# A change to a kernel

A Trainium2 kernel in raw Bass. Each change is traced through the code before it is run; then its result is given, and at the end why.

## The inputs

From the reference program:

~~~python
D_MODEL = 1024
BATCH = 1
SEQ = 512
DEPTH = 1
D_PLE = 256
HEAD_DIM = 64
ROPE_DIM = HEAD_DIM // 4
ROPE_THETA = 500000.0
N_HEADS_A = 8
N_HEADS_B = 8
WIDTH_A = N_HEADS_A * HEAD_DIM
WIDTH_B = N_HEADS_B * HEAD_DIM
N_IDX_HEADS = 8
IDX_DIM = 64
TOPK_MAX = 256
Q_BLOCK = 128
EPS = 1e-6
NEG = -1e30
SPLITS = (WIDTH_A, HEAD_DIM, HEAD_DIM, WIDTH_A,
          N_IDX_HEADS * IDX_DIM, IDX_DIM, N_IDX_HEADS,
          WIDTH_B, WIDTH_B, WIDTH_B, N_HEADS_B, WIDTH_B)
D_IN = sum(SPLITS)
ROPE_THETA_2 = 10000.0
BLOCK = 128
SWA_HEADS = 8
SWA_KV_HEADS = 2
SWA_GROUP = SWA_HEADS // SWA_KV_HEADS
WINDOW = 128
MLA_HEADS = 8
MLA_NOPE_DIM = 64
MLA_ROPE_DIM = 32
MLA_V_DIM = 64
MLA_QK_DIM = MLA_NOPE_DIM + MLA_ROPE_DIM
Q_LORA_RANK = 384
KV_LORA_RANK = 256
D_FF = -(-8 * D_MODEL // (3 * 256)) * 256
IN_WIDTH = int(sum(IN_SIZES))
IN_OFFSETS = [int(v) for v in np.cumsum(IN_SIZES)[:-1]]
_drawn_inputs = setup_inputs
def setup_inputs(seed=0):
    out = dict(first_inputs(seed))
    for name, value in second_inputs(seed + 1).items():
        if name != "x":
            out[name + "_2"] = value
    return out
def setup_inputs(seed=0):
    import zlib
    import numpy as np
    out = dict(_drawn_inputs(seed))
    spreads = {}
    factors = {'g_post': 4.427,
     'g_ple': 4.707,
     'mix_norm_g_2': 8.0,
     'swa_sinks_2': 182.463,
     'q_norm_g_2': 8.0,
     'kv_norm_g_2': 8.0,
     'ffn_norm_g_2': 5.708,
     'final_norm_g_2': 23.931}
    for name, (base, spread) in spreads.items():
        noise = np.random.default_rng([zlib.crc32(name.encode()), seed]).standard_normal(out[name].shape)
        drawn = base * np.exp(spread * noise) if base else spread * noise
        out[name] = __import__('jax').numpy.asarray(drawn.astype(out[name].dtype))
    for name, factor in factors.items():
        out[name] = (out[name] * factor).astype(out[name].dtype)
    return out
~~~

## The kernel

This version passes the check below. Parts that the changes do not touch are left out, as marked.

~~~python
from contextlib import ExitStack
import numpy as np
import concourse.bass as bass
from concourse import mybir
F32 = mybir.dt.float32
F32R = mybir.dt.float32r
BF16 = mybir.dt.bfloat16
ALU = mybir.AluOpType
ACT = mybir.ActivationFunctionType
P = 128
S = 512
NB = S // P
D = 1024
KD = D // P
DH = 64
H = 8
# ... lines 17 to 30 left out
SM_KI, SM_WI, SM_FB, SM_KA, SM_VA = 0, 64, 72, 80, 144
# ... lines 32 to 125 left out
        self.name, self.index = name, index
# ... lines 127 to 137 left out
NU = NB * H
# ... lines 139 to 156 left out
PT_W = NB * (NB + 1)
RING = 5
LAG_R, LAG_T, LAG_HI, LAG_LO, LAG_PV = 2, 4, 4, 5, 8
# ... lines 160 to 213 left out
def build(nc, dram, out):
    ctx = ExitStack()
    with ctx:
        def sb(name, shape, dt=F32):
            return ctx.enter_context(nc.sbuf_tensor(name, shape, dt))
        def sem(name):
            return ctx.enter_context(nc.semaphore(name))
        def place(name, offset, shape, dt=F32):
            with ExitStack() as st:
                if offset:
                    st.enter_context(nc.sbuf_tensor("below_" + name, [P, int(offset * 256)], F32))
                return st.enter_context(nc.sbuf_tensor(name, shape, dt))
        rT = sb("rT", [P, NB])
# ... lines 227 to 253 left out
        qiS = place("qiS", 40, [P, H, S], F32R)
# ... lines 255 to 272 stand in the diff
        qaS = place("qaS", 8, [P, H, S], F32R)
        gA, gB = place("gA", 115, [P, NB, S]), place("gB", 32, [P, NB, S])
        sgM = [place(f"sgM{i}", at, [P, NB, S]) for i, at in enumerate((123, 0, 8, 92))]
# ... lines 276 to 282 left out
        zH, zL = place("zH", 115, [P, NB, S], F32R), [place(f"zL{i}", at, [P, 2, S], F32R) for i, at in enumerate((16, 36))]
        z_hi1 = [t[:, j, :] for t in (zH, uH) for j in range(NB)]
        z_lo1 = [zL[j // 2][:, j % 2, :] for j in range(NB)] + [uL[:, j, :] for j in range(NB)]
        pT2 = place("pT2", 0, [P, 2, PT_W, P], F32R)
        tm2 = place("tm2", 16, [P, NB, S])
        sp2 = place("sp2", 24, [P, NB, H, P], F32R)
        sqS = place("sqS", 40, [P, H, S], F32R)
# ... lines 290 to 296 stand in the diff
        ql = place("ql", 92.5, [P, NB, QR])
        cqH, cqL = place("cqH", 28, [P, 3, S], F32R), place("cqL", 34, [P, 3, S], F32R)
        kvl = place("kvl", 88, [P, NB, KVR + MR])
# ... lines 300 to 306 stand in the diff
        sgN0, sgN1, sgN3 = place("sgN0", 115, [P, NB, S]), place("sgN1", 123, [P, NB, S]), place("sgN3", 28, [P, NB, S])
# ... lines 308 to 310 left out
        uH2, uL2 = place("uH2", 40, [P, KD, S], F32R), place("uL2", 56, [P, KD, S], F32R)
# ... lines 312 to 320 left out
        def tab(name):
            o, w = _C[name]
            return cst[:, o - P:o - P + w]
# ... lines 324 to 326 left out
        filled = [sem(f"filled{i}") for i in range(8)]
        emptied = [sem(f"emptied{i}") for i in range(8)]
        w_landed = [sem(f"w_landed{i}") for i in range(2)]
        w_hi_ready, w_lo_ready, w_used = sem("w_hi_ready"), sem("w_lo_ready"), sem("w_used")
        x_landed = [sem(f"x_landed{i}") for i in range(4)]
        gains_landed, cst_landed, small_landed, p_landed = sem("gains_landed"), sem("cst_landed"), sem("small_landed"), sem("p_landed")
        ones_ready, half_ready = sem("ones_ready"), sem("half_ready")
        sq_ready, sum_ready, rt_ready = sem("sq_ready"), sem("sum_ready"), sem("rt_ready")
        diag_ready = sem("diag_ready")
        a_hi_ready, a_lo_ready = sem("a_hi_ready"), sem("a_lo_ready")
        roped, kr_copied = sem("roped"), sem("kr_copied")
        logf_ready, cum_stored = sem("logf_ready"), sem("cum_stored")
        cum_landed = [sem(f"cum_landed{i}") for i in range(2)]
        lf_in, lf_ln = sem("lf_in"), sem("lf_ln")
        scored, idx_done, chosen = sem("scored"), sem("idx_done"), sem("chosen")
        qb_scaled = sem("qb_scaled")
        biased, exped = sem("biased"), sem("exped")
        u_mul, u_hi_ready, u_lo_ready = sem("u_mul"), sem("u_hi_ready"), sem("u_lo_ready")
        gate_ready = sem("gate_ready")
        split_hi, split_lo, v_lo_ready = sem("split_hi"), sem("split_lo"), sem("v_lo_ready")
        row_inv, scaled, sinked, p_hi = sem("row_inv"), sem("scaled"), sem("sinked"), sem("p_hi")
        pair_hi_ready, pair_lo_ready = sem("pair_hi_ready"), sem("pair_lo_ready")
        head_landed = [sem(f"head_landed{i}") for i in range(2)]
        mla_hi_ready, mla_lo_ready = sem("mla_hi_ready"), sem("mla_lo_ready")
        x_back, x_stored = sem("x_back"), sem("x_stored")
        sg_ready, z_ready = sem("sg_ready"), sem("z_ready")
        p_hi_ready, p_lo_ready = sem("p_hi_ready"), sem("p_lo_ready")
        x_new, y_ready = sem("x_new"), sem("y_ready")
        ql_sq, ql_r, ql_scaled = sem("ql_sq"), sem("ql_r"), sem("ql_scaled")
        c_hi_ready, c_lo_ready = sem("c_hi_ready"), sem("c_lo_ready")
        mk_ready = sem("mk_ready")
# ... lines 358 to 363 stand in the diff
            return ((tQ, tK)[part][:, :], (qbT, kbT)[part][:, 0, :], (tQ, tK)[part][:, :], (qbT, kbT)[part][:, 1, :])[j].bitcast(F32R)
        def pair_lo(part, j):
            return (qbT, kbT)[part][:, j, :].bitcast(F32R)
        def att_done(name):
            b, n = USE[name + ".o"][H - 1]
            return emptied[b], n + 1
# ... lines 370 to 372 left out
        def wait_emptied(eng, stage, i):
            b, n = USE[stage][i]
            eng.wait_ge(emptied[b], n + 1)
        def bank_of(stage, i):
            return bank[USE[stage][i][0]]
        def empties(ins, stage, i):
            ins.then_inc(emptied[USE[stage][i][0]], 1)
# ... lines 380 to 391 left out
        def p_views(a, i, pt, part):
            h, b = a.units[i]
            at = [p_place(a, h, kb, b) for kb in p_order(a, h, b)]
# ... lines 395 to 409 left out
        def _(sp_):
            sp_.dma_start(gv[:], dram["gains"]).then_inc(gains_landed, 16)
            xv = dram["xT"].rearrange("(k p) t -> p k t", p=P)
            def load(c):
# ... lines 414 to 418 left out
                for arr, r0, c0, w, off in ps:
                    src = dram[arr][0, r0:r0 + per * P, c0:c0 + w].rearrange("(k p) n -> p k n", p=P)
                    sp_.dma_start(v[:, :, off:off + w], src).then_inc(w_landed[c % 2], 16)
            def load_cum(h):
                sp_.dma_start(cB[:, h % 2, :], cum_dram[h:h + 1, :].broadcast_to([P, S])).then_inc(cum_landed[h % 2], 16)
            def stack_head(h):
# ... lines 425 to 427 left out
                hi, lo = ([f(p, h // 2)[r, :] for p in range(2)] for f in (pair_hi, pair_lo))
# ... lines 429 to 477 left out
        def _(pool):
# ... lines 479 to 493 left out
            def lo_quarter(c, q):
                n = CHUNKS[c][0] * CHUNKS[c][1] // 4
                at = slice(q * n, q * n + n)
                if q == 0:
                    pool.wait_ge(w_hi_ready, c + 1)
                ins = pool.tensor_tensor(out=w_lo[:, c % 2, at], in0=w_raw[:, c % 2, at],
# ... lines 500 to 519 left out
            def split_pair(j):
                for p, t in enumerate((qbT, kbT)):
                    pool.wait_ge(pair_hi_ready, 2 * j + p + 1)
                    pool.tensor_tensor(out=pair_lo(p, j), in0=t[:, j, :], in1=pair_hi(p, j).bitcast(F32),
                                       op=ALU.subtract).then_inc(pair_lo_ready, 1)
            def split_head(h):
                for p, (t, m_) in enumerate(((mqT, mQ), (mkT, mK))):
                    pool.wait_ge(mla_hi_ready, 2 * h + p + 1)
                    pool.tensor_tensor(out=m_[0:MQK, h % 2, 1, :], in0=t[0:MQK, h, :],
                                       in1=m_[0:MQK, h % 2, 0, :].bitcast(F32), op=ALU.subtract).then_inc(mla_lo_ready, 1)
# ... lines 530 to 545 left out
        def _(act):
            nxt = [0]
            def hi_through(c_end):
                for c in range(nxt[0], min(c_end + 1, len(CHUNKS))):
# ... lines 550 to 553 left out
                    act.activation(w_hi[:, c % 2, 0:n], w_raw[:, c % 2, 0:n], ACT.Copy).then_inc(w_hi_ready, 1)
# ... lines 555 to 558 left out
            def evac(stage, i, dst, src=None, scale=1.0):
                wait_filled(act, stage, i)
                src = bank_of(stage, i)[:] if src is None else src
                empties(act.activation(dst, src, ACT.Copy, scale=scale), stage, i)
            def square(n, j, src):
# ... lines 564 to 566 left out
                act.activation(sq[:, j % 2, :], src, ACT.Square).then_inc(sq_ready, 1)
# ... lines 568 to 571 left out
            def hi_half(c, q):
                n = CHUNKS[c][0] * CHUNKS[c][1] // 2
                at = slice(q * n, q * n + n)
# ... lines 575 to 584 left out
                act.activation(t, t, ACT.Silu).then_inc(gate_ready, 1)
            def gate_sigmoid(block, q):
# ... lines 587 to 601 stand in the diff
                            wait_filled(act, name + ".o", u // NB - 2)
                        wait_filled(act, name + ".t", u)
                        act.activation(p_views(a, u, pt, 0), t_view(a, u), ACT.Copy).then_inc(p_hi, 1)
                    if 0 <= i < NU:
                        h, b = a.units[i]
                        k0, k1 = a.keys(b)
                        s = sc_[:, i % RING, 0:(k1 - k0) * P]
                        act.wait_ge(biased, a.index * NU + i + 1)
                        act.activation(s, s, ACT.Exp, bias=nbias[:, i:i + 1], scale=scale,
                                       accum_out=sums[:, i:i + 1]).then_inc(exped, 1)
                        if name == "swa":
                            act.activation(rsum[:, i:i + 1], snk[:, 0, h:h + 1], ACT.Exp,
                                           bias=nbias[:, i:i + 1]).then_inc(sinked, 1)
                    for n, at in enumerate(SIDE_SPLIT[name]):
                        if at <= i < at + 2:
                            hi_half(UNITS[SIDE[name][1]][0] + n, i - at)
                    if name == "dsa" and i > NU:
                        silu((i - NU - 1) // NB, (i - NU - 1) % NB)
                    if name == "mla" and i > NU:
                        gate_sigmoid(2, i - NU - 1)
                    if SIDE_NEXT <= i < SIDE_NEXT + 2:
                        hi_half(UNITS[SIDE[name][1]][0] + 2, i - SIDE_NEXT)
            def split_high(tm_, st, n_roped):
                act.wait_ge(roped, n_roped)
# ... lines 626 to 631 stand in the diff
            act.wait_ge(gains_landed, 16)
            for j in range(KD):
                act.wait_ge(x_landed[j // 2], 16)
                act.activation(aH[:, j, :], xT[:, j, :], ACT.Copy, scale=gv[:, GV["pre"] + j:GV["pre"] + j + 1]).then_inc(a_hi_ready, 1)
# ... lines 636 to 651 left out
            hi_through(UNITS["sm"][0] + UNITS["sm"][1] + 1)
# ... lines 653 to 655 left out
                evac("qb", j, qbT[:, j, :])
            act.wait_ge(roped, 3)
# ... lines 658 to 664 stand in the diff
                if i >= RING:
                    act.wait_ge(idx_done, i - RING + 1)
                wait_filled(act, "idx", i)
                empties(act.activation(sp[:, i % RING, 0:nk], bank_of("idx", i)[:, 0:nk], ACT.Relu), "idx", i)
            ahead("kb")
            evac("cum", 0, cT[:, :], src=bank_of("cum", 0)[0:H, :], scale=-8.0)
            for j in range(NB):
                evac("kb", j, kbT[:, j, :])
# ... lines 673 to 681 stand in the diff
            split_high(tmA, spA, 4)
            hi_through(UNITS["m0"][0])
# ... lines 684 to 690 stand in the diff
                if i == 3:
                    hi_through(UNITS["m2"][0] + 1)
# ... lines 693 to 702 left out
            def sums_high(base, y, z_hi, next_y, next_w):
                for t in range(KD):
# ... lines 705 to 709 left out
                    act.activation(z_hi[t], y[:, t, :], ACT.Copy).then_inc(u_hi_ready, 1)
            sums_high(0, yA, z_hi1, "yb1", "wo0")
            for j in range(2):
                act.wait_ge(p_landed, 16)
                act.activation(pH[:, j, :], pr[:, j, :], ACT.Copy).then_inc(p_hi_ready, 1)
# ... lines 715 to 727 left out
            for j in range(KD):
                act.wait_ge(x_new, j + 1)
                act.activation(aH[:, j, :], xT[:, j, :], ACT.Copy).then_inc(a_hi_ready, 1)
# ... lines 731 to 750 left out
            for j in range(KD):
                act.wait_ge(x_new, 8 + j + 1)
                act.activation(aH[:, j, :], xT[:, j, :], ACT.Copy, scale=gv[:, GV["mix"] + j:GV["mix"] + j + 1]).then_inc(a_hi_ready, 1)
# ... lines 754 to 758 left out
            for b in range(NB):
                evac("sq", b, tm2[:, b, :], scale=rT[:, b:b + 1])
            ahead("skv")
            for b in range(NB):
                evac("skv", b, skv[:, b, :], src=bank_of("skv", b)[:, 0:256], scale=rT[:, b:b + 1])
            hi_through(UNITS["skv"][0] + UNITS["skv"][1] + 1)
            split_high(tm2, sp2, 4 + NB)
            act.wait_ge(roped, 4 + 2 * NB)
# ... lines 767 to 773 stand in the diff
                for b in range(NB):
                    evac(u, b, t[:, b, :], src=bank_of(u, b)[:, 0:full], scale=rT[:, b:b + 1])
# ... lines 776 to 782 left out
                act.activation(qs[:, n, 4:8], qs[:, n, 0:4], ACT.Sqrt, scale=1.0 / w, bias=EPS).then_inc(ql_r, 1)
            hi_through(UNITS["n0"][0] + 1)
            for stage, tiles, dst, g, base in (("t.cq", 3, cqH, "q", 0), ("t.ck", 2, ckH, "kv", 3)):
                for j in range(tiles):
# ... lines 787 to 793 stand in the diff
                for b in range(NB):
                    evac(f"uq{i}", b, uq[i][:, b, :], src=bank_of(f"uq{i}", b)[:, 0:QR])
            for i in range(2):
                ahead(f"ukv{i}")
                for b in range(NB):
# ... lines 799 to 811 stand in the diff
                act.activation(uH2[:, i, :], o[:, i % 4, :], ACT.Copy).then_inc(u_hi_ready, 1)
# ... lines 813 to 818 left out
            for j in range(KD):
# ... lines 820 to 822 left out
                act.activation(aH[:, j, :], xT[:, j, :], ACT.Copy, scale=gv[:, GV["ffn"] + j:GV["ffn"] + j + 1]).then_inc(a_hi_ready, 1)
# ... lines 824 to 826 left out
            for f in range(DFF // 256):
# ... lines 828 to 831 left out
                for j in range(2):
                    t = 2 * f + j
                    act.wait_ge(ff_prod, t + 1)
                    act.activation(fH[:, t, :], fg[:, j, :], ACT.Copy).then_inc(ff_hi, 1)
# ... lines 836 to 840 left out
            for b in range(NB):
# ... lines 842 to 845 left out
                act.activation(qs[:, 1, b:b + 1], qs[:, 0, b:b + 1], ACT.Sqrt, scale=1.0 / D, bias=EPS).then_inc(act_step, 1)
        @block.vector
        def _(dve):
            steps, ropes = [0], [0]
            def link(ins):
# ... lines 851 to 856 stand in the diff
                base = 8 * (n - 1)
# ... lines 858 to 862 left out
                else:
                    dve.wait_ge(sum_ready, base + j)
                    dve.tensor_tensor(out=ssum[:], in0=ssum[:], in1=sq[:, j % 2, :], op=ALU.add).then_inc(sum_ready, 1)
            def rms(n):
                wait_emptied(dve, f"norm{n}", 0)
                dve.reciprocal(rT[:], rT[:]).then_inc(rt_ready, 1)
# ... lines 869 to 875 left out
            def rope(x, shape, half, cos, sin, t0, t1):
# ... lines 877 to 882 left out
                dve.tensor_tensor(out=x2, in0=x2, in1=t1, op=ALU.add).then_inc(roped, 1)
# ... lines 884 to 896 left out
                rope(x, None, half, cos, sin, t0, t1)
# ... lines 898 to 907 stand in the diff
                        n = (k1 - k0) * P
                        if i >= RING:
                            wait_filled(dve, name + ".t", i - RING)
                        wait_filled(dve, name + ".l", i)
                        empties(dve.tensor_tensor_reduce(
                            out=sc_[:, i % RING, 0:n], in0=bank_of(name + ".l", i)[:, 0:n], in1=k_bias(h, b),
                            scale=1.0, scalar=-3e38, op0=ALU.add, op1=ALU.max, accum_out=mx[:, i:i + 1]),
                            name + ".l", i)
                    if LAG_R <= i < NU + LAG_R:
                        c = slice(i - LAG_R, i - LAG_R + 1)
                        dve.wait_ge(exped, a.index * NU + i - LAG_R + 1)
                        if name == "swa":
                            dve.wait_ge(sinked, i - LAG_R + 1)
                            link(dve.tensor_tensor(out=sums[:, c], in0=sums[:, c], in1=rsum[:, c], op=ALU.add))
                        dve.reciprocal(rsum[:, c], sums[:, c]).then_inc(row_inv, 1)
                    if 0 <= i < NU:
                        wait_emptied(dve, name + ".l", i)
                        if name == "swa":
                            dve.tensor_scalar(nbias[:, i:i + 1], mx[:, i:i + 1], -scale, snk[:, 1, h:h + 1],
                                              ALU.mult, ALU.min).then_inc(biased, 1)
# ... lines 928 to 934 stand in the diff
                                                  in1=p_views(a, u, pt, 0).bitcast(F32), op=ALU.subtract),
                                name + ".t", u)
                    if name == "fox" and i in PAIR_HI_AT:
                        split_pair(PAIR_HI_AT[i])
                    if name == "mla" and i < NU and i % NB == NB - 1 and i // NB + 2 < H:
                        split_head(i // NB + 2)
                    for j in range(NB):
                        if i == side_end(name, j) + 1:
                            gate_tile(SIDE[name][0], j, {"fox": gA[:, j, :], "dsa": gates1[j], "swa": gates2[j],
                                                         "mla": gates2[2 * NB + j]}[name])
# ... lines 945 to 953 left out
            def split_head(h):
                if h >= 2:
                    wait_filled(dve, "mla.l", NB * (h - 1) - 1)
                for t, m_ in ((mqT, mQ), (mkT, mK)):
                    dve.tensor_copy(m_[0:MQK, h % 2, 0, :], t[0:MQK, h, :]).then_inc(mla_hi_ready, 1)
            splits = [0]
            def split_low(tm_, st):
                for b in range(NB):
                    splits[0] += 1
                    dve.wait_ge(split_hi, splits[0])
                    dve.tensor_tensor(out=st[:, b, :, DH:P], in0=tm_[:, b, :].rearrange("p (h d) -> p h d", h=H),
                                      in1=st[:, b, :, 0:DH].bitcast(F32), op=ALU.subtract).then_inc(split_lo, 1)
            def twice_low(dst, hi, src):
                splits[0] += 2
                dve.wait_ge(split_hi, splits[0])
                for c in range(2):
                    dve.tensor_tensor(out=dst[:, :, c * DH:(c + 1) * DH], in0=src,
                                      in1=hi[:, :, c * DH:(c + 1) * DH].bitcast(F32), op=ALU.subtract).then_inc(split_lo, 1)
            def blend(base, names, y, part, z_hi, z_lo, gates):
                def low(t):
                    dve.wait_ge(u_hi_ready, 2 * base + 8 + t + 1)
                    dve.tensor_tensor(out=z_lo[t], in0=y[:, t, :], in1=z_hi[t].bitcast(F32),
                                      op=ALU.subtract).then_inc(u_lo_ready, 1)
                for half in range(2):
# ... lines 978 to 983 left out
                    for j in range(NB):
# ... lines 985 to 989 left out
                        dve.tensor_tensor(out=y[:, t, :], in0=y[:, t, :], in1=part[:, t % 2, :],
                                          op=ALU.add).then_inc(z_ready, 1)
# ... lines 992 to 995 left out
            for j in range(KD):
                dve.wait_ge(a_hi_ready, j + 1)
                dve.scalar_tensor_tensor(out=aL[:, j, :], in0=xT[:, j, :], scalar=gv[:, GV["pre"] + j:GV["pre"] + j + 1],
                                         in1=aH[:, j, :].bitcast(F32), op0=ALU.mult, op1=ALU.subtract).then_inc(a_lo_ready, 1)
# ... lines 1000 to 1003 left out
            dve.tensor_copy(diag16[:], tab("causal")[:, 3 * P:4 * P]).then_inc(half_ready, 1)
# ... lines 1005 to 1009 left out
            for b in range(NB):
                wait_emptied(dve, "sm", b)
# ... lines 1012 to 1014 left out
            dve.scalar_tensor_tensor(out=lf[:, 1, :], in0=lf[:, 0, :], scalar=-1.0, in1=lf[:, 0, :],
                                     op0=ALU.mult, op1=ALU.min).then_inc(lf_in, 1)
# ... lines 1017 to 1019 left out
            twice_low(kdI[:, 1], kdI[:, 0], sm[:, :, SM_KI:SM_KI + DH])
            link(dve.tensor_scalar(sm[:, :, SM_WI:SM_WI + H], sm[:, :, SM_WI:SM_WI + H], (H ** -0.5) * (DH ** -0.5),
                                   None, ALU.mult))
            link(dve.tensor_scalar(lf[:, 2, :], lf[:, 0, :], 0.0, None, ALU.min))
            for j in range(H):
                evac("t.qi", j, qiS[:, j, :])
# ... lines 1026 to 1032 stand in the diff
            for i in range(24):
                h, b = i // 3, 1 + i % 3
                lo, hi = span[b]
                dve_in = sp[:, i % RING, 0:hi - lo]
                w = sm[:, b, SM_WI + h:SM_WI + h + 1]
                wait_emptied(dve, "idx", i)
                if h == 0:
                    dve.tensor_scalar(sc[:, lo:hi], dve_in, w, None, ALU.mult).then_inc(idx_done, 1)
                else:
                    dve.wait_ge(idx_done, i - 2)
                    dve.scalar_tensor_tensor(out=sc[:, lo:hi], in0=dve_in, scalar=w, in1=sc[:, lo:hi],
                                             op0=ALU.mult, op1=ALU.add).then_inc(idx_done, 1)
            dve.wait_ge(idx_done, 24)
            for b in range(1, NB):
                lo, hi = span[b]
                ins = dve.tensor_tensor(out=sc[:, hi - P:hi], in0=sc[:, hi - P:hi], in1=tab("causal")[:, 3 * P:4 * P],
# ... lines 1049 to 1052 left out
            def top_rounds(n):
                for r in range(n):
                    for b in range(1, NB):
                        lo, hi = span[b]
                        ins = dve.max(out=m8[:, b - 1, :], in_=sc[:, lo:hi])
                    link(ins)
                    for b in range(1, NB):
                        lo, hi = span[b]
# ... lines 1061 to 1065 left out
            dve.wait_ge(cum_stored, 16)
            split_pair(0)
# ... lines 1068 to 1080 stand in the diff
            rope_blocks(tmA[:, :, :].rearrange("p b (h d) -> p b h d", h=H), H, 8, "1", rp)
            split_low(tmA, spA)
            top_rounds(TOPK // 8 - ROUNDS_FIRST - ROUNDS_NEXT)
            link(dve.tensor_scalar(sc[:], sc[:], TAKEN * 0.9, NEG, ALU.is_gt, ALU.mult))
# ... lines 1085 to 1091 stand in the diff
                if i >= 5:
                    gate_tile("m1", i - 5, gates1[NB + i - 5])
                if i < 8:
                    att, g = ((attA, gA), (attB, gB))[i // 4]
# ... lines 1096 to 1098 left out
                    mult(tmp[:, i % 2, :], att[:, i % 4, :], g[:, i % 4, :]).then_inc(u_mul, 1)
                if i >= 1:
                    dve.wait_ge(u_hi_ready, i)
                    dve.tensor_tensor(out=uL[:, i - 1, :], in0=tmp[:, (i - 1) % 2, :],
                                      in1=uH[:, i - 1, :].bitcast(F32), op=ALU.subtract).then_inc(u_lo_ready, 1)
# ... lines 1104 to 1106 left out
            for j in range(2):
                dve.wait_ge(p_hi_ready, j + 1)
                dve.tensor_tensor(out=pL[:, j, :], in0=pr[:, j, :], in1=pH[:, j, :].bitcast(F32),
                                  op=ALU.subtract).then_inc(p_lo_ready, 1)
            def residual(n, gname, after, gnext):
                for j in range(9):
                    if j < 8:
# ... lines 1114 to 1116 left out
                        dve.tensor_tensor(out=xT[:, j, :], in0=xT[:, j, :], in1=tmp[:, j % 2, :],
                                          op=ALU.add).then_inc(x_new, 1)
# ... lines 1119 to 1122 left out
            def low_x(n, j, gnext):
                dve.wait_ge(a_hi_ready, 8 * n + j + 1)
                g = 1.0 if gnext is None else gv[:, GV[gnext] + j:GV[gnext] + j + 1]
                dve.scalar_tensor_tensor(out=aL[:, j, :], in0=xT[:, j, :], scalar=g, in1=aH[:, j, :].bitcast(F32),
                                         op0=ALU.mult, op1=ALU.subtract).then_inc(a_lo_ready, 1)
# ... lines 1128 to 1132 left out
            for t in range(9):
                if t < 8:
                    wait_emptied(dve, f"e{t // 4}", t % 4)
                    wait_emptied(dve, f"pg{t // 4}", t % 4)
                    mult(oT[:, t, :], sg[:, t % 2, :], eT[:, t, :]).then_inc(y_ready, 1)
# ... lines 1138 to 1147 left out
            for b in range(NB):
                wait_emptied(dve, "skv", b)
                rope_block(skv[:, b, 0:2 * DH].rearrange("p (h d) -> p h d", h=2), b, 2, 32, "2", rp2)
            split_low(tm2, sp2)
# ... lines 1152 to 1158 stand in the diff
                evac("t.sk", j, skS[:, j // 2, j % 2, :])
            for n, (t, w) in enumerate(((ql, QR), (kvl, KVR))):
                dve.wait_ge(ql_r, n + 1)
                link(dve.reciprocal(qs[:, n, 4:8], qs[:, n, 4:8]))
                for b in range(NB):
                    dve.tensor_scalar(t[:, b, 0:w], t[:, b, 0:w], qs[:, n, 4 + b:5 + b], None,
                                      ALU.mult).then_inc(ql_scaled, 1)
            rope_blocks(kvl[:, :, KVR:KVR + MR].rearrange("p b (h d) -> p b h d", h=1), 1, 16, "3", rp2)
            for stage, tiles, hi, lo, g, base in (("t.cq", 3, cqH, cqL, "q", 0), ("t.ck", 2, ckH, ckL, "kv", 3)):
                for j in range(tiles):
                    dve.wait_ge(c_hi_ready, base + j + 1)
                    empties(dve.scalar_tensor_tensor(
# ... lines 1171 to 1177 stand in the diff
                for b in range(NB):
                    kr = kvl[:, b, KVR:KVR + MR].rearrange("p (o d) -> p o d", o=1).broadcast_to([P, 4, MR])
                    ins = dve.tensor_copy(mk[i][:, b, :, DH:MQK], kr)
# ... lines 1181 to 1183 left out
            for i in range(2):
# ... lines 1185 to 1187 left out
                rope_blocks(uq4[:, :, :, DH:MQK], 4, 16, "3", rp3)
            for i in range(2):
                for b in range(NB):
# ... lines 1191 to 1198 stand in the diff
                if i == 0:
                    wait_emptied(dve, "t.mq0", 3)
                    wait_emptied(dve, "t.mk0", 3)
# ... lines 1202 to 1208 stand in the diff
                o = (oA, oB)[i // 4]
                dve.wait_ge(u_hi_ready, 16 + i + 1)
                dve.tensor_tensor(out=uL2[:, i, :], in0=o[:, i % 4, :], in1=uH2[:, i, :].bitcast(F32),
                                  op=ALU.subtract).then_inc(u_lo_ready, 1)
# ... lines 1213 to 1223 left out
            for f in range(DFF // 256):
# ... lines 1225 to 1229 left out
                for j in range(2):
# ... lines 1231 to 1234 left out
                    mult(fg[:, j, :], fg[:, j, :], fu[:, j, :]).then_inc(ff_prod, 1)
                for j in range(2):
                    t = 2 * f + j
                    dve.wait_ge(ff_hi, t + 1)
                    dve.tensor_tensor(out=fL[:, t, :], in0=fg[:, j, :], in1=fH[:, t, :].bitcast(F32),
                                      op=ALU.subtract).then_inc(ff_lo, 1)
# ... lines 1241 to 1245 left out
            for step in range(NB + 1):
                if step < NB:
                    for half in range(2):
# ... lines 1249 to 1252 left out
                        ins = dve.tensor_tensor(out=part, in0=bank_of("down", i)[:], in1=part, op=ALU.add)
                    ins.then_inc(fin_sq, 1)
                if step >= 1:
# ... lines 1256 to 1258 left out
                    dve.scalar_tensor_tensor(out=xr[:, b, :], in0=xr[:, b, :], scalar=qs[:, 1, 4 + b:5 + b], in1=gfin[:],
                                             op0=ALU.mult, op1=ALU.mult).then_inc(fin_ready, 1)
        @block.tensor
        def _(pe):
# ... lines 1263 to 1333 left out
            def attention(name, scores, values, sc_, pt, v_stage=None):
                a = ATT[name]
                for i in range(NU + LAG_PV + 1):
# ... lines 1337 to 1352 left out
                    if LAG_T <= i < NU + LAG_T:
# ... lines 1354 to 1356 left out
                        pe.wait_ge(scaled, a.index * NU + u + 1)
                        o = open_bank(name + ".t", u)
                        for at, kb in enumerate(p_order(a, h, b)):
                            src = sc_[:, u % RING, (kb - k0) * P:(kb - k0 + 1) * P]
                            ins = pe.transpose(o[:, at * P:(at + 1) * P], src, ident[:])
                        fills(ins, name + ".t", u)
                    if i >= LAG_PV + NB - 1 and (i - LAG_PV + 1) % NB < 2:
# ... lines 1364 to 1370 left out
                        o = bank_of(name + ".o", h)
                        for kb in ((0, 3), (1, 2))[half]:
# ... lines 1373 to 1382 stand in the diff
                side(name, side_count(name, NU + LAG_PV), 2 * SIDE_ALL)
# ... lines 1384 to 1404 left out
            pe.wait_ge(split_lo, NB)
            for j in range(H):
                turn_tile("t.qi", j, lambda b: spI[:, b, j, :].bitcast(F32))
            pe.wait_ge(split_lo, NB + 2)
# ... lines 1409 to 1420 left out
            pe.wait_ge(split_lo, NB + 4)
# ... lines 1422 to 1425 left out
            for jb in range(NB):
                ins = pe.matmul(o[0:H, :], lf[:, 3, jb * H:(jb + 1) * H], tab("cum")[:, (3 - jb) * P:(3 - jb) * P + S],
                                start=(jb == 0), stop=(jb == NB - 1))
            fills(ins, "cum", 0)
            gemm("kb", aH, aL, False)
# ... lines 1431 to 1444 stand in the diff
            side("dsa", 0, SIDE_FIRST["dsa"])
# ... lines 1446 to 1452 stand in the diff
                gemm(u, uH, uL, False, u_from(None, 4 * (n % 2)), k_first=4 * (n % 2))
# ... lines 1454 to 1464 left out
            spread(4)
# ... lines 1466 to 1475 stand in the diff
            pe.wait_ge(ql_scaled, 4)
            for j in range(3):
                turn_tile("t.cq", j, lambda b: ql[:, b, j * P:(j + 1) * P])
            side("swa", 4, SIDE_FIRST["swa"])
# ... lines 1480 to 1483 left out
                wait_emptied(pe, "t.sq", j)
# ... lines 1485 to 1491 stand in the diff
                    turn_tile(f"t.mq{i}", j, lambda b: uq[i][:, b, j * MQK:(j + 1) * MQK], rows=MQK)
            def turn_mk(i):
                pe.wait_ge(kr_copied, 2)
                pe.wait_ge(mk_ready, 4 * i + 4)
                for j in range(4):
                    turn_tile(f"t.mk{i}", j, lambda b: mk[i][:, b, j, :], rows=MQK)
# ... lines 1498 to 1506 left out
            side("mla", 8, 12)
            turn_mk(1)
            side("mla", 12, 16)
            for j in range(4):
                wait_emptied(pe, "t.mk1", j)
            def mla_scores(h, qs_, ks_):
# ... lines 1513 to 1519 stand in the diff
                gemm(f"wp{n}", z_hi, z_lo, False, u_from(None, 24))
# ... lines 1521 to 1554 left out
def kernel(**inputs):
# ... lines 1556 to 1566 left out
    dram = {n: nc.dram_tensor(f"in_{n}", a.shape, mybir.dt.from_np(a.dtype), kind="ExternalInput").ap()
# ... lines 1568 to 1572 left out
~~~

## The check

Each version is built for the chip and then run in the instruction-level simulator with its race detector on. The run must end, and the outputs must be finite and agree with the reference within bounds. A version can fail by a data race, a semaphore race, a deadlock, NaN or inf, wrong values, a read of memory that it has not written, or a refusal by the build. The simulator fills memory that was never written with NaN and refuses most reads of bytes that still belong to an earlier tile.

## Change 1, to the kernel above

~~~diff
--- before.py
+++ after.py
@@ -255,18 +255,19 @@
         kiS = place("kiS", 56, [P, 2, S], F32R)
         kdI = place("kdI", 60, [P, 2, NB, P], F32R)
         kaS = place("kaS", 64, [P, 2, S], F32R)
-        vaS = place("vaS", 68, [P, 2, NB, P], F32R)
+        vaS = place("vaS", 68, [P, NB, 2, DH], F32R)
         sm = place("sm", 94, [P, NB, SM_W])
         rp = place("rp", 104, [P, 2, 256])
         sc = place("sc", 72, [P, 9 * P])
         sp = place("sp", 78, [P, RING, S])
         attB = place("attB", 90, [P, NB, S])
+        low_rows, low_rows2 = place("low_rows", 88, [DH, S]), place("low_rows2", 60, [DH, S])
         attA = place("attA", 98, [P, NB, S])
         cT = place("cT", 102, [H, S])
         qbT, kbT = place("qbT", 0, [P, NB, S]), place("kbT", 8, [P, NB, S])
         fQ, fK = place("fQ", 16, [P, 2, S], F32R), place("fK", 20, [P, 2, 2, S], F32R)
         tQ, tK = place("tQ", 102, [P, S]), place("tK", 104, [P, S])
-        vbS = place("vbS", 28, [P, 2, NB, S], F32R)
+        vbS = place("vbS", 28, [P, NB, H, 2, DH], F32R)
         pT = place("pT", 44, [P, 2, PT_W, P], F32R)
         cB = place("cB", 98, [P, 2, S])
         tmA = place("tmA", 0, [P, NB, S])
@@ -290,7 +291,7 @@
         skv = place("skv", 56, [P, NB, 256])
         kd2 = place("kd2", 60, [P, 2, 2, NB, P], F32R)
         skS = place("skS", 68, [P, 2, 2, S], F32R)
-        vsS = place("vsS", 76, [P, 2, 2, NB, P], F32R)
+        vsS = place("vsS", 76, [P, 2, NB, 2, DH], F32R)
         sc2 = place("sc2", 92.5, [P, RING, S])
         oA = place("oA", 102.5, [P, NB, S])
         rp2, rp3 = place("rp2", 102.5, [P, 2, 256]), place("rp3", 98.5, [P, 2, 256])
@@ -300,7 +301,7 @@
         ckH, ckL = place("ckH", 20, [P, 2, S], F32R), place("ckL", 24, [P, 2, S], F32R)
         mk = [place(f"mk{i}", 6 * i, [P, NB, 4, MQK]) for i in range(2)]
         uq = [place(f"uq{i}", 92.5 - 80.5 * i, [P, NB, QR]) for i in range(2)]
-        mvS = place("mvS", 44, [P, 2, NB, H, DH], F32R)
+        mvS = place("mvS", 44, [P, NB, H, 2, DH], F32R)
         mqT, mkT = place("mqT", 60, [P, H, S]), place("mkT", 76, [P, H, S])
         mQ, mK = place("mQ", 28, [P, 2, 2, S], F32R), place("mK", 36, [P, 2, 2, S], F32R)
         oB = place("oB", 20, [P, NB, S])
@@ -358,6 +359,7 @@
         ff_act, ff_prod, ff_hi, ff_lo = sem("ff_act"), sem("ff_prod"), sem("ff_hi"), sem("ff_lo")
         fin_ready, fin_sq, fin_rms, stored = sem("fin_ready"), sem("fin_sq"), sem("fin_rms"), sem("stored")
         dve_step, act_step = sem("dve_step"), sem("act_step")
+        rows_moved = sem("rows_moved")
         x_dram = nc.dram_tensor("x_scratch", (P, KD * S), F32, kind="Internal").ap()
         cum_dram = nc.dram_tensor("cum_scratch", (H, S), F32, kind="Internal").ap()
         def pair_hi(part, j):
@@ -587,15 +589,16 @@
                 wait_emptied(act, ("m", "n")[block - 1] + str(q // NB), q % NB)
                 t = (gates1, gates2)[block - 1][q]
                 act.activation(t, t, ACT.Sigmoid).then_inc(sg_ready, 1)
-            def exps(name, sc_, pt, att):
+            def exps(name, sc_, pt, rows):
                 a = ATT[name]
                 scale = MQK ** -0.5 if name == "mla" else DH ** -0.5
                 for i in range(NU + LAG_PV + 1):
                     if i > LAG_PV and (i - LAG_PV) % NB == 0:
                         h = (i - LAG_PV) // NB - 1
-                        r = slice(DH * (h % 2), DH * (h % 2) + DH)
+                        if h:
+                            wait_emptied(act, name + ".o", h - 1)
                         wait_filled(act, name + ".o", h)
-                        empties(act.activation(att[r, h // 2, :], bank_of(name + ".o", h)[r, :], ACT.Copy), name + ".o", h)
+                        act.activation(rows[:, :], bank_of(name + ".o", h)[DH:P, :], ACT.Copy).then_inc(rows_moved, 1)
                     if LAG_HI <= i < NU + LAG_HI:
                         u = i - LAG_HI
                         if u % NB == 0 and u >= 2 * NB:
@@ -626,6 +629,8 @@
                 for b in range(NB):
                     act.activation(st[:, b, :, 0:DH], tm_[:, b, :].rearrange("p (h d) -> p h d", h=H),
                                    ACT.Copy).then_inc(split_hi, 1)
+            def once_high(dst, src):
+                act.activation(dst, src, ACT.Copy).then_inc(split_hi, 1)
             def twice_high(dst, src):
                 for c in range(2):
                     act.activation(dst[:, :, c * DH:(c + 1) * DH], src, ACT.Copy).then_inc(split_hi, 1)
@@ -658,7 +663,7 @@
             twice_high(kdI[:, 0], sm[:, :, SM_KI:SM_KI + DH])
             wait_filled(act, "t.ki", 1)
             twice_high(kdI[:, 0], sm[:, :, SM_KA:SM_KA + DH])
-            twice_high(vaS[:, 0], sm[:, :, SM_VA:SM_VA + DH])
+            once_high(vaS[:, :, 0, :], sm[:, :, SM_VA:SM_VA + DH])
             for i in range(24):
                 h, b = i // 3, 1 + i % 3
                 nk = (b + 1) * P
@@ -673,9 +678,10 @@
             ahead("vb")
             for b in range(NB):
                 wait_filled(act, "vb", b)
-                act.activation(vbS[:, 0, b, :], bank_of("vb", b)[:], ACT.Copy, scale=rT[:, b:b + 1]).then_inc(split_hi, 1)
+                act.activation(vbS[:, b, :, 0, :], bank_of("vb", b)[:].rearrange("p (h d) -> p h d", h=H), ACT.Copy,
+                               scale=rT[:, b:b + 1]).then_inc(split_hi, 1)
             hi_through(UNITS["ga"][0] + 1)
-            exps("fox", sp, pT, attB)
+            exps("fox", sp, pT, low_rows)
             for b in range(NB):
                 evac("qa", b, tmA[:, b, :], scale=rT[:, b:b + 1])
             hi_through(UNITS["gb"][0] + 1)
@@ -684,7 +690,7 @@
             for j in range(H):
                 evac("t.qa", j, qaS[:, j, :])
             hi_through(UNITS["m0"][0] + 1)
-            exps("dsa", sp, pT, attA)
+            exps("dsa", sp, pT, low_rows)
             for i in range(8):
                 act.wait_ge(u_mul, i + 1)
                 act.activation(uH[:, i, :], tmp[:, i % 2, :], ACT.Copy).then_inc(u_hi_ready, 1)
@@ -767,7 +773,7 @@
             for kv in range(2):
                 twice_high(kd2[:, kv, 0], skv[:, :, kv * DH:(kv + 1) * DH])
             for kv in range(2):
-                twice_high(vsS[:, 0, kv], skv[:, :, (2 + kv) * DH:(3 + kv) * DH])
+                once_high(vsS[:, kv, :, 0, :], skv[:, :, (2 + kv) * DH:(3 + kv) * DH])
             for n, (u, t, w) in enumerate((("ql", ql, QR), ("kvl", kvl, KVR))):
                 ahead(u)
                 full = CHUNKS[UNITS[u][0]][1]
@@ -787,7 +793,7 @@
                     wait_filled(act, stage, j)
                     act.activation(dst[:, j, :], bank_of(stage, j)[:], ACT.Copy,
                                    scale=gv[:, GV[g] + j:GV[g] + j + 1]).then_inc(c_hi_ready, 1)
-            exps("swa", sc2, pT2, oA)
+            exps("swa", sc2, pT2, low_rows2)
             wait_emptied(act, "swa.t", NU - 1)
             for i in range(2):
                 ahead(f"uq{i}")
@@ -799,13 +805,13 @@
                     src = bank_of(f"ukv{i}", b)[:].rearrange("p (h d) -> p h d", h=4)
                     wait_filled(act, f"ukv{i}", b)
                     act.activation(mk[i][:, b, :, 0:DH], src[:, :, 0:DH], ACT.Copy).then_inc(mk_ready, 1)
-                    act.activation(mvS[:, 0, b, 4 * i:4 * i + 4, :], src[:, :, DH:2 * DH], ACT.Copy).then_inc(split_hi, 1)
+                    act.activation(mvS[:, b, 4 * i:4 * i + 4, 0, :], src[:, :, DH:2 * DH], ACT.Copy).then_inc(split_hi, 1)
             hi_through(UNITS["n2"][0] + 1)
             for i in range(2):
                 for j in range(4):
                     evac(f"t.mk{i}", j, mkT[0:MQK, 4 * i + j, :], src=bank_of(f"t.mk{i}", j)[0:MQK, :])
             wait_emptied(act, "t.mq1", 3)
-            exps("mla", sc2, pT2, oB)
+            exps("mla", sc2, pT2, low_rows2)
             for i in range(8):
                 o = (oA, oB)[i // 4]
                 act.wait_ge(*att_done("swa" if i < 4 else "mla"))
@@ -851,6 +857,10 @@
                 steps[0] += 1
                 ins.then_inc(dve_step, 1)
                 dve.wait_ge(dve_step, steps[0])
+            def once_low(dst, hi, src):
+                splits[0] += 1
+                dve.wait_ge(split_hi, splits[0])
+                dve.tensor_tensor(out=dst, in0=src, in1=hi.bitcast(F32), op=ALU.subtract).then_inc(split_lo, 1)
             def mult(o, a, b):
                 return dve.tensor_tensor(out=o, in0=a, in1=b, op=ALU.mult)
             def add_sq(n, j):
@@ -898,10 +908,16 @@
             def evac(stage, i, dst, src=None):
                 wait_filled(dve, stage, i)
                 empties(dve.tensor_copy(dst, bank_of(stage, i)[:] if src is None else src), stage, i)
-            def softmax(name, sc_, pt, k_bias):
+            def softmax(name, sc_, pt, k_bias, rows, att):
                 a = ATT[name]
                 scale = MQK ** -0.5 if name == "mla" else DH ** -0.5
-                for i in range(NU + LAG_LO):
+                for i in range(NU + LAG_PV + 2):
+                    if i > LAG_PV + 1 and (i - LAG_PV - 1) % NB == 0:
+                        h = (i - LAG_PV - 1) // NB - 1
+                        dve.wait_ge(rows_moved, a.index * H + h + 1)
+                        empties(dve.tensor_tensor(out=att[DH * (h % 2):DH * (h % 2) + DH, h // 2, :],
+                                                  in0=bank_of(name + ".o", h)[0:DH, :], in1=rows[:, :], op=ALU.add),
+                                name + ".o", h)
                     if 0 <= i < NU:
                         h, b = a.units[i]
                         k0, k1 = a.keys(b)
@@ -928,7 +944,7 @@
                         else:
                             dve.tensor_scalar(nbias[:, i:i + 1], mx[:, i:i + 1], -scale, None,
                                               ALU.mult).then_inc(biased, 1)
-                    if i >= LAG_LO:
+                    if LAG_LO <= i < NU + LAG_LO:
                         u = i - LAG_LO
                         dve.wait_ge(p_hi, a.index * NU + u + 1)
                         empties(dve.tensor_tensor(out=p_views(a, u, pt, 1), in0=t_view(a, u),
@@ -1026,7 +1042,7 @@
             for j in range(2):
                 evac("t.ki", j, kiS[:, j, :])
             twice_low(kdI[:, 1], kdI[:, 0], sm[:, :, SM_KA:SM_KA + DH])
-            twice_low(vaS[:, 1], vaS[:, 0], sm[:, :, SM_VA:SM_VA + DH])
+            once_low(vaS[:, :, 1, :], vaS[:, :, 0, :], sm[:, :, SM_VA:SM_VA + DH])
             dve.wait_ge(lf_ln, 1)
             dve.tensor_tensor(out=lf[:, 3, :], in0=lf[:, 2, :], in1=lf[:, 1, :], op=ALU.subtract).then_inc(logf_ready, 1)
             span = {1: (0, 2 * P), 2: (2 * P, 5 * P), 3: (5 * P, 9 * P)}
@@ -1068,13 +1084,14 @@
             for b in range(NB):
                 splits[0] += 1
                 dve.wait_ge(split_hi, splits[0])
-                empties(dve.scalar_tensor_tensor(out=vbS[:, 1, b, :], in0=bank_of("vb", b)[:], scalar=rT[:, b:b + 1],
-                                                 in1=vbS[:, 0, b, :].bitcast(F32), op0=ALU.mult, op1=ALU.subtract), "vb", b)
+                empties(dve.scalar_tensor_tensor(out=vbS[:, b, :, 1, :], in0=bank_of("vb", b)[:].rearrange("p (h d) -> p h d", h=H),
+                                                 scalar=rT[:, b:b + 1], in1=vbS[:, b, :, 0, :].bitcast(F32),
+                                                 op0=ALU.mult, op1=ALU.subtract), "vb", b)
             def fox_bias(h, b):
                 if b == 0:
                     dve.wait_ge(cum_landed[h % 2], 16 * (h // 2 + 1))
                 return cB[:, h % 2, 0:(b + 1) * P]
-            softmax("fox", sp, pT, fox_bias)
+            softmax("fox", sp, pT, fox_bias, low_rows, attB)
             top_rounds(ROUNDS_NEXT)
             for b in range(NB):
                 wait_emptied(dve, "qa", b)
@@ -1085,7 +1102,8 @@
             for j in range(NB):
                 gate_tile("gb", j, gB[:, j, :])
             softmax("dsa", sp, pT,
-                    lambda h, b: tab("causal")[:, 3 * P:4 * P] if b == 0 else sc[:, span[b][0]:span[b][1]])
+                    lambda h, b: tab("causal")[:, 3 * P:4 * P] if b == 0 else sc[:, span[b][0]:span[b][1]],
+                    low_rows, attA)
             dve.wait_ge(*att_done("fox"))
             dve.wait_ge(*att_done("dsa"))
             for i in range(9):
@@ -1152,7 +1170,7 @@
             for kv in range(2):
                 twice_low(kd2[:, kv, 1], kd2[:, kv, 0], skv[:, :, kv * DH:(kv + 1) * DH])
             for kv in range(2):
-                twice_low(vsS[:, 1, kv], vsS[:, 0, kv], skv[:, :, (2 + kv) * DH:(3 + kv) * DH])
+                once_low(vsS[:, kv, :, 1, :], vsS[:, kv, :, 0, :], skv[:, :, (2 + kv) * DH:(3 + kv) * DH])
             for j in range(H):
                 evac("t.sq", j, sqS[:, j, :])
             for j in range(4):
@@ -1171,7 +1189,7 @@
                         out=lo[:, j, :], in0=bank_of(stage, j)[:], scalar=gv[:, GV[g] + j:GV[g] + j + 1],
                         in1=hi[:, j, :].bitcast(F32), op0=ALU.mult, op1=ALU.subtract), stage, j)
             dve.wait_ge(x_stored, 16)
-            softmax("swa", sc2, pT2, lambda h, b: tab("band")[:, P:2 * P] if b == 0 else tab("band"))
+            softmax("swa", sc2, pT2, lambda h, b: tab("band")[:, P:2 * P] if b == 0 else tab("band"), low_rows2, oA)
             dve.wait_ge(*att_done("swa"))
             wait_emptied(dve, "swa.t", NU - 1)
             for i in range(2):
@@ -1191,8 +1209,8 @@
                     splits[0] += 1
                     dve.wait_ge(split_hi, splits[0])
                     src = bank_of(f"ukv{i}", b)[:].rearrange("p (h d) -> p h d", h=4)
-                    empties(dve.tensor_tensor(out=mvS[:, 1, b, 4 * i:4 * i + 4, :], in0=src[:, :, DH:2 * DH],
-                                              in1=mvS[:, 0, b, 4 * i:4 * i + 4, :].bitcast(F32), op=ALU.subtract), f"ukv{i}", b)
+                    empties(dve.tensor_tensor(out=mvS[:, b, 4 * i:4 * i + 4, 1, :], in0=src[:, :, DH:2 * DH],
+                                              in1=mvS[:, b, 4 * i:4 * i + 4, 0, :].bitcast(F32), op=ALU.subtract), f"ukv{i}", b)
             for i in range(2):
                 for j in range(4):
                     evac(f"t.mq{i}", j, mqT[0:MQK, 4 * i + j, :], src=bank_of(f"t.mq{i}", j)[0:MQK, :])
@@ -1202,7 +1220,7 @@
                     for h in range(2):
                         split_head(h)
             wait_emptied(dve, "t.mk1", 3)
-            softmax("mla", sc2, pT2, lambda h, b: tab("causal")[:, (3 - b) * P:4 * P])
+            softmax("mla", sc2, pT2, lambda h, b: tab("causal")[:, (3 - b) * P:4 * P], low_rows2, oB)
             for i in range(8):
                 if i >= 4:
                     gate_tile("n3", i - 4, gates2[3 * NB + i - 4])
@@ -1373,10 +1391,10 @@
                             q0, q1 = a.queries(kb)
                             cols = slice(q0 * P, q1 * P)
                             at = p_place(a, h, kb, q0)
-                            for m, (vp, pp) in enumerate(((0, 0), (0, 1), (1, 0))):
-                                probs = pt[:, pp, at:at + q1 - q0, :].rearrange("p k q -> p (k q)")
-                                ins = pe.matmul(o[:, cols], values(h, kb, vp), probs,
-                                                start=(kb == 0 and m == 0), stop=(kb == 2 and m == 2),
+                            for part_ in range(2):
+                                probs = pt[:, part_, at:at + q1 - q0, :].rearrange("p k q -> p (k q)")
+                                ins = pe.matmul(o[:, cols], values(h, kb).rearrange("p c d -> p (c d)"), probs,
+                                                start=(kb == 0 and part_ == 0), stop=(kb == 2 and part_ == 1),
                                                 skip_group_check=True)
                         if half == 1:
                             fills(ins, name + ".o", h)
@@ -1431,14 +1449,14 @@
             gemm("vb", aH, aL, True)
             side("fox", 0, SIDE_FIRST["fox"])
             attention("fox", stacked(lambda h: fQ[:, h % 2, :], lambda h, m: fK[:, h % 2, m, :]),
-                      lambda h, kb, m: vbS[:, m, kb, (h // 2) * P:(h // 2 + 1) * P], sp, pT, "vb")
+                      lambda h, kb: vbS[:, kb, h, :, :], sp, pT, "vb")
             first = UNITS["gb"][0]
             for k in range(CHUNKS[first][0]):
                 for j in range(NB):
                     part("gb", first, j, aH, aL, False, None, 0, k, k + 1)
             for j in range(H):
                 if j == 0:
-                    pe.wait_ge(split_lo, 2 * NB + 6)
+                    pe.wait_ge(split_lo, 2 * NB + 5)
                 turn_tile("t.qa", j, lambda b: spA[:, b, j, :].bitcast(F32))
                 if j % 2:
                     part("gb", first + 1, j // 2, aH, aL, False, None, 0, 0, CHUNKS[first + 1][0])
@@ -1446,7 +1464,7 @@
             for j in range(H):
                 wait_emptied(pe, "t.qa", j)
             attention("dsa", stacked(lambda h: qaS[:, h, :], lambda h, m: kaS[:, m, :]),
-                      lambda h, kb, m: vaS[:, m, kb, :], sp, pT)
+                      lambda h, kb: vaS[:, kb, :, :], sp, pT)
             for n in range(2, 4):
                 gemm(f"m{n}", aH, aL, False)
             for n, u in enumerate(("ya0", "yb0", "ya1", "yb1")):
@@ -1466,10 +1484,10 @@
             gemm("skv", aH, aL, True)
             gemm("ql", aH, aL, True)
             gemm("kvl", aH, aL, True)
-            pe.wait_ge(split_lo, 3 * NB + 6)
+            pe.wait_ge(split_lo, 3 * NB + 5)
             for j in range(H):
                 turn_tile("t.sq", j, lambda b: sp2[:, b, j, :].bitcast(F32))
-            pe.wait_ge(split_lo, 3 * NB + 10)
+            pe.wait_ge(split_lo, 3 * NB + 9)
             for j in range(4):
                 turn_tile("t.sk", j, lambda b: kd2[:, j // 2, j % 2, b, :].bitcast(F32))
             side("swa", 0, 4)
@@ -1485,7 +1503,7 @@
             for j in range(4):
                 wait_emptied(pe, "t.sk", j)
             attention("swa", stacked(lambda h: sqS[:, h, :], lambda h, m: skS[:, h // 4, m, :]),
-                      lambda h, kb, m: vsS[:, m, h // 4, kb, :], sc2, pT2)
+                      lambda h, kb: vsS[:, h // 4, kb, :, :], sc2, pT2)
             def turn_mq(i):
                 pe.wait_ge(roped, 6 + 2 * NB + i)
                 for j in range(4):
@@ -1513,7 +1531,7 @@
                 q, k = mQ[0:MQK, h % 2], mK[0:MQK, h % 2]
                 return ((q[:, 0, qs_], k[:, 0, ks_]), (q[:, 0, qs_], k[:, 1, ks_]), (q[:, 1, qs_], k[:, 0, ks_]))
             attention("mla", mla_scores,
-                      lambda h, kb, m: mvS[:, m, kb, 2 * (h // 2):2 * (h // 2) + 2, :].rearrange("p h d -> p (h d)"), sc2, pT2, "ukv1")
+                      lambda h, kb: mvS[:, kb, h, :, :], sc2, pT2, "ukv1")
             for n, u in enumerate(("za0", "zb0", "za1", "zb1")):
                 gemm(u, uH2, uL2, False, u_from(None, 16 + 4 * (n % 2)), k_first=4 * (n % 2))
             for n in range(2):
~~~

### Trace

1. Hunks in order.
- Layouts: `vaS`, `vbS`, `vsS`, `mvS` put hi and lo side by side in the last 128 columns; byte sizes of `vbS` and `mvS` unchanged, those of `vaS` and `vsS` halved.
- New `low_rows` (88 to 90 KiB) and `low_rows2` (60 to 62 KiB), both `[DH, S]` F32, partitions 0-63.
- New semaphore `rows_moved`.
- ACT `exps`: copies `.o` bank rows `DH:P` to `rows`, increments `rows_moved`, no longer empties `.o`; new `wait_emptied(act, name + ".o", h - 1)`.
- `once_high`/`once_low` replace `twice_*` for `vaS` and `vsS` (`split_hi`, `split_lo`, `splits`).
- `vb` and `ukv` splits are re-indexed.
- DVE `softmax`: loop to `NU + LAG_PV + 2`, adds bank rows `0:DH` and `rows` into `att`, empties `.o`; the lo step is bounded above.
- PE: two PV matmuls per key block, `values(h, kb)`; `split_lo` thresholds each drop by 1.

2. Arithmetic. lhsT is `[128 keys, (2, DH)]`, so output rows 0-63 hold Vhi·P and rows 64-127 hold Vlo·P, accumulated over `part_` 0 and 1. Their sum is (Vhi+Vlo)(Phi+Plo). `vbS[:, kb, h, :, :]`, `vaS[:, kb, :, :]`, `vsS[:, h // 4, kb, :, :]` and `mvS[:, kb, h, :, :]` are each 128 contiguous columns. `start` sits on kb=0, part_=0, the first matmul issued; `stop` on kb=2, part_=1, the last in order 0, 3, 1, 2. The values are right.

3. `split_lo` counts. qi split 4 (its lines are left out; `pe.wait_ge(split_lo, NB)` gives it), ki 6, ka 8, va once 9, `split_low(tmA)` 13 = 2·4+5. `split_low(tm2)` gives 17 = 3·4+5; two `twice_low` on `kd2` give 21 = 3·4+9; the two `vsS` give 23. The old constants fit with va at 10 (14, 18, 22). `split_hi` and `splits` drop together: va +1 on both sides, vsS +1 +1 on both sides. The `vb` and `ukv` lows increment `emptied`, not `split_lo`. The counts agree.

4. Is `vsS` lo ordered before PE reads it? PE waits for 21 only, but DVE's `evac("t.sk", j, ...)` follows the `once_low` calls, and PE runs `wait_emptied(pe, "t.sk", j)` before attention. For `vaS`, count 13 includes count 9.

5. `rows_moved` and the `.o` bank. ACT: i=12 gives h=0, i=16 h=1, i=40 h=7 (range 41). DVE: i=13 gives h=0, i=41 h=7 (range 42). Eight increments per attention from ACT alone; the wait `a.index * H + h + 1` is 1..8 for index 0, up to 32. The definition of `a.index` is left out; the printed `biased` wait uses it the same way with `NU`. DVE reads the bank only after the ACT copy completes, so the two engines do not overlap on it. The rewrite of `rows` for head h follows `wait_emptied(act, name + ".o", h - 1)`, incremented by the DVE add that read it. `emptied` still gets one increment per head, so `att_done` now marks the DVE write of `att`.

6. Cycle? ACT at i=16 waits for the DVE add at i=13. That add needs ACT i=12, earlier. ACT i=12 waits for the `.o` fill at PE i=12 (half 1), which needs lo of units up to 3, done by DVE i=8. PE reopening an `.o` bank now waits for the DVE add instead of the ACT copy. The printed ACT wait on `.o`, `u // NB - 2`, puts head h+2's probabilities after head h's fill; the bank map `USE` is left out. DVE at i=13 places the add first in the trip, ahead of `wait_filled(.l, 13)`, and the waits of trip 12 on `.l` 12, `exped` 11 and `p_hi` 8 come from PE and ACT trips ≤ 12. PE's next `.o` opening is at i=15. No cycle forms.

7. Extended DVE trips 37..41. `LAG_R` and `0 <= i < NU` branches are bounded, the lo branch is newly bounded. `PAIR_HI_AT` and `side_end` are left out; a side tile ending at i ≥ 37 would never have run in the old range, so none is expected there. The variable `h` set by the add is overwritten before the `swa` use when i < 32.

8. Legality of the add. `in0` is PSUM rows 0-63, `in1` SBUF rows 0-63, `out` SBUF at partition 0 or 64. The Trainium skill, "PSUM — Partial Sum Buffer", allows VectorE one tensor input from PSUM, which holds. The Trainium skill, "VectorE: DVE Perf Modes", has the compiler compare the start partitions of SBUF inputs; only one is present. The ACT copy moves partitions 64-127 to 0-63; the Trainium skill does not say whether a shifted output of 64 partitions is refused. Both starts are quadrant-aligned.

9. Bytes under `low_rows`, 88 to 90 KiB. `sp` at 78 is 5·512·4 = 10240 bytes and ends at 88; `attB` starts at 90. `sc` is 72 to 76.5. No printed first-block tensor lies there; `kvl` at 88 belongs to block two. Placements in the left-out lines cannot be checked. First write is fox i=12, first read i=13. Across attentions, dsa h=0 has no `emptied` wait: ACT dsa i=0 waits on `biased`, issued by DVE after the fox h=7 add and after `wait_emptied(dve, name + ".l", i)`, and DVE's `att`-add is earlier on a strict-FIFO queue. ACT also waits `roped` 4 in `split_high`, raised by later DVE work.

10. Bytes under `low_rows2`, 60 to 62 KiB. `kd2` covers 60 to 68 (2·2·4·128·4 = 8192). Its last readers are the `t.sk` transposes; PE waits on their emptying before swa, and ACT's first write follows `wait_filled(swa.o, 0)`. Safe for swa.

11. `mqT = place("mqT", 60, [P, H, S])` covers 60 to 76; head 0 is 512·4 = 2048 bytes, exactly 60 to 62. Does `mqT` head 0 overwrite `low_rows2` too early? DVE runs `dve.wait_ge(*att_done("swa"))` before `evac("t.mq0", 0, mqT[0:MQK, 0, :])`, so the last swa add has finished.

12. Does mla's copy destroy `mqT` head 0 while live? Readers: DVE `split_head(0)` (`tensor_copy` from `t[0:MQK, h, :]`) and Pool `split_head(0)` (`in0=t[0:MQK, h, :]`, incrementing `mla_lo_ready`). ACT's first write at mla i=12 follows the fill of `mla.o` 0, downstream of head 0 scores, which read `q[:, 1, qs_]`, the Pool output. The `mla_lo_ready` wait ahead of the mla scores is left out, but those scores need it, and Pool's completion implies `mla_hi_ready` for the DVE copy. Later `split_head(i // NB + 2)` reads heads 2..7, at 64 KiB and above; head 1 is 62 to 64. No later read of head 0 is printed.

13. New DVE writes of `att`. `oA` at 102.5 aliases `rp2`; the ropes using it precede the swa add on DVE. `oB` (20 to 28) aliases `ckH`/`ckL`, whose PE readers precede mla. `attA` at 98 aliases `cB` and `tQ`/`tK`, last used in fox. Each add follows the ACT copy that stood where the old write did, so every old ordering is inherited. Readers wait on `att_done`, except the mla wait for DVE's `uL2`, which arrives through `u_hi_ready`.

14. Weighing. Counts, banks and aliases close. The riskiest new access is ACT's write of `low_rows2` over `mqT` head 0 in mla, closed by `wait_filled(act, name + ".o", h)` behind head 0's scores. Residual risks are the partition-shifted operands and unseen placements at 88 to 90 KiB. The version is expected to pass.

Verdict before the run: it passes the check (chance of passing: 77 in 100).

### Result

The version failed with a data race.

~~~text
RaceCondition: Single-core race (core 0)
WRITE(uL2) without proper synchronization with prior op READ(low_rows2) which is DVE instruction #1246, but this WRITE is only synchronized with DVE instructions through #1245.
Prior Instruction I-5115 : DVE TensorTensor wait:S[rows_moved]>=32 out=[dt.float32@oB_set+132608:[[2048, 64], [1, 512]]] in=[dt.float32@bank0_set:[[512, 64], [1, 512]], dt.float32@low_rows2_set:[[512, 64], [1, 512]]] op=AluOpType.add  update:S[emptied0]++1
Current Instruction I-5121 : DVE TensorTensor wait:S[u_hi_ready]>=19 out=[dt.float32r@uL2_set+1024:[[4096, 128], [1, 512]]] in=[dt.float32@oA_set+1024:[[2048, 128], [1, 512]], dt.float32@uH2_set+1024:[[4096, 128], [1, 512]]] op=AluOpType.subtract  update:S[u_lo_ready]++1
~~~

## Trying a fix

The prior line is the DVE add for `mla` head 7: `rows_moved` 32 is 3 * 8 + 7 + 1, and it reads `low_rows2` at 60 to 62 KiB. The current line writes `uL2[:, 2, :]`: `uL2` starts at 56 and each tile takes 2 KiB, so tile 2 covers the same bytes. Its wait, `u_hi_ready` 16 + 2 + 1 = 19, comes from ACT, which for `i < 4` waits only for `att_done("swa")`. DVE program order alone does not prove the add's read finished. The change set this off by placing `low_rows2` there and giving DVE a read of it. A repair needs the last add's completion before tile 2. DVE itself can wait for `att_done("mla")` directly after `softmax`, as it already does after swa and before the first block's split; moving `low_rows2` would rest on unseen placements.

~~~diff
--- before.py
+++ after.py
@@ -1222,4 +1222,5 @@
             wait_emptied(dve, "t.mk1", 3)
             softmax("mla", sc2, pT2, lambda h, b: tab("causal")[:, (3 - b) * P:4 * P], low_rows2, oB)
+            dve.wait_ge(*att_done("mla"))
             for i in range(8):
                 if i >= 4:
~~~

The added wait reaches its count when the head 7 add increments `emptied0`, so every `uL2` write follows every read of `low_rows2`. The add stands earlier on DVE and depends on no later DVE work, so no cycle arises. ACT already waits for the same count at `i = 4`, and no count or byte total changes. What remains is a later race over the moved rows in code that the first failure hid, which seems unlikely. Chance of passing: 88 in 100.

The patched version passed the check.

The run confirms that one wait closes the race and that no second fault was hidden; the patched version was not run on a chip. The patch cures the fault, since the wait counts the completion of the very read at risk. It orders slightly more than the fault needs: tiles 0 and 1 of `uL2` now also wait for the head 7 add, though tile 2 alone shares its bytes. Every part of the change stays.

## Why change 1 failed

The deciding rule comes from the message: queue order on DVE does not count as synchronization between an earlier read and a later write of the same bytes. Before the change, neither `low_rows2` nor DVE's read of it existed, so these lines needed no wait of their own.

The chip case is not run, and likely only the checker objects. The add's output starts at partition 64, while the next DVE output in the printed lines, `uL2[:, 0, :]`, starts at 0; whether a gate tile comes between rests on `side_end`, which is left out. The Trainium skill, "VectorE: DVE Perf Modes", models such an instruction as held until earlier Vector instructions finish. The page calls this a model, not a vendor statement.

The trace in hindsight. Steps 10 to 12 checked the bytes under `low_rows2` against `kd2` and `mqT`, which are written before the mla copies. Step 11 asked who writes 60 to 62 KiB after the last swa read, but no step asked it for the last mla read.

Step 13 came closest: "except the mla wait for DVE's `uL2`, which arrives through `u_hi_ready`". That is true for the reads of `oB`, but the step treated the `uL2` loop only as a reader of `oB`, never as a writer of 60 to 62 KiB.

Step 14's "Counts, banks and aliases close" was therefore false for aliases. The `split_lo` counts (13, 17, 21) recount correctly, and the patched version passed with them unchanged.

To carry over. When a change places a new scratch tensor at a fixed SBUF offset, list every tensor whose range covers those bytes. Check that semaphore waits, direct or through a chain, or an explicit drain order the next writer after the completion of the scratch's last reader, even when both run on the same engine.
